# A change to a kernel

A Trainium2 kernel in raw Bass. Each change is traced through the code before it is run; then its result is given, and at the end why.

## The inputs

From the reference program:

~~~python
D_MODEL = 1024
BATCH = 1
SEQ = 512
DEPTH = 1
GRID_W = 64
CTX_LEN = 256
D_A = 1024
HEAD_A = 64
N_HEADS_A = D_A // HEAD_A
DECAY_LORA = 64
ICLR_LORA = 64
GATE_LORA = 128
N_DIR = 2
D_B = 512
POOL_WINDOWS = (2, 4, 8, 16)
POOL_GROUP = D_B // len(POOL_WINDOWS)
N_BRANCH = 2
PEER_HEADS = 8
PEER_NKEYS = 128
PEER_EXPERTS = PEER_NKEYS * PEER_NKEYS
PEER_QDIM = 256
PEER_HALF = PEER_QDIM // 2
PEER_TOPK = 16
PEER_BLOCK = 128
RMS_EPS = 1e-6
GN_EPS = 64e-5
L2_EPS = 1e-12
SHIFT_COLS = 3 * D_A + N_DIR * DECAY_LORA + N_DIR * ICLR_LORA + GATE_LORA
IN_COLS = SHIFT_COLS + D_B + N_BRANCH * D_MODEL
kernel_name = 'hybrid_rwkv7_pool_peer_dit_block'
_drawn_inputs = setup_inputs
def setup_inputs(seed: int = 0) -> dict:
    key = jax.random.key(seed)
    ks = list(jax.random.split(key, 32))
    L, D = DEPTH, D_MODEL
    def nrm(i, shape, scale):
        return jax.random.normal(ks[i], shape, jnp.float32) * scale
    return {
        'x': nrm(0, (BATCH, SEQ, D), 1.0),
        'c': nrm(1, (BATCH, D), 1.0),
        'ctx': nrm(2, (BATCH, CTX_LEN, D), 1.0),
        'c_ctx': nrm(3, (D,), 1.0),
        'w_mod': nrm(4, (L, D, 6 * D), 0.5 * D ** -0.5),
        'b_mod': nrm(5, (L, 6 * D), 0.02),
        'g_pre_mix': 1.0 + nrm(6, (L, D), 0.05),
        'g_post_mix': 1.0 + nrm(7, (L, D), 0.05),
        'g_pre_ffn': 1.0 + nrm(8, (L, D), 0.05),
        'g_post_ffn': 1.0 + nrm(9, (L, D), 0.05),
        'w_in': nrm(10, (L, D, IN_COLS), D ** -0.5),
        'b_gate': nrm(11, (L, N_BRANCH * D), 0.02),
        'mu_shift': jax.random.uniform(ks[12], (L, SHIFT_COLS), jnp.float32),
        'w0': jax.random.uniform(ks[13], (L, N_DIR, D_A), jnp.float32, -6.0, -1.0),
        'w2': nrm(14, (L, N_DIR, DECAY_LORA, D_A), 0.1 * DECAY_LORA ** -0.5),
        'a0': nrm(15, (L, N_DIR, D_A), 0.1),
        'a2': nrm(16, (L, N_DIR, ICLR_LORA, D_A), 0.1 * ICLR_LORA ** -0.5),
        'g2': nrm(17, (L, GATE_LORA, D_A), GATE_LORA ** -0.5),
        'k_k': 0.85 + nrm(18, (L, D_A), 0.05),
        'k_a': 1.0 + nrm(19, (L, D_A), 0.05),
        'r_k': nrm(20, (L, D_A), 0.1),
        'ln_x_w': 1.0 + nrm(21, (L, D_A), 0.05),
        'ln_x_b': nrm(22, (L, D_A), 0.02),
        'w_a_out': nrm(23, (L, D_A, D), D_A ** -0.5),
        'w_pool': nrm(24, (L, len(POOL_WINDOWS), POOL_GROUP, POOL_GROUP), POOL_GROUP ** -0.5),
        'pool_scale': 1.0 + nrm(25, (L, D_B), 0.05),
        'w_b_out': nrm(26, (L, D_B, D), D_B ** -0.5),
        'w_o': nrm(27, (L, D, D), D ** -0.5),
        'peer_wq': nrm(28, (L, D, PEER_HEADS * PEER_QDIM), D ** -0.5),
        'peer_keys': nrm(29, (L, PEER_HEADS, 2, PEER_NKEYS, PEER_HALF), PEER_HALF ** -0.5),
        'peer_u': nrm(30, (L, PEER_EXPERTS, D), D ** -0.5),
        'peer_v': nrm(31, (L, PEER_EXPERTS, D), D ** -0.5),
    }
def setup_inputs(seed=0):
    import zlib
    import numpy as np
    out = dict(_drawn_inputs(seed))
    spreads = {}
    factors = {'g_post_ffn': 3.79, 'b_gate': 3.617, 'w2': 5.135, 'ln_x_b': 3.492}
    for name, (base, spread) in spreads.items():
        noise = np.random.default_rng([zlib.crc32(name.encode()), seed]).standard_normal(out[name].shape)
        drawn = base * np.exp(spread * noise) if base else spread * noise
        out[name] = jnp.asarray(drawn.astype(out[name].dtype))
    for name, factor in factors.items():
        out[name] = (out[name] * factor).astype(out[name].dtype)
    return out
~~~

## The kernel

This version passes the check below. Parts that the changes do not touch are left out, as marked.

~~~python
import numpy as np
import concourse.bass as bass
from concourse import mybir
from contextlib import ExitStack
FP32 = mybir.dt.float32
F32R = mybir.dt.float32r
U32 = mybir.dt.uint32
ALU = mybir.AluOpType
ACT = mybir.ActivationFunctionType
AX = mybir.AxisListType
P = 128
D = 1024
KT = D // P
SEQ, CTX = 512, 256
T = CTX + SEQ
# ... lines 16 to 18 left out
NPAIR = D // P
NDIR = 2
# ... lines 21 to 25 left out
HB = 32
MODG = 12
GRID_W = 64
# ... lines 29 to 36 left out
GV_C, GV_CCTX, GV_BMOD = 0, 8, 16
GV_GPM, GV_GPOM, GV_GPF, GV_GPOF = 64, 72, 80, 88
# ... lines 39 to 49 left out
class Chain:
    def __init__(self, eng, sem):
        self.eng, self.sem, self.n = eng, sem, 0
    def loop(self):
        self.eng.sem_clear(self.sem)
        self.n = 0
    def __call__(self, ins):
        ins.then_inc(self.sem, 1)
        self.n += 1
        self.eng.wait_ge(self.sem, self.n)
def hold(eng, gate, sem, value):
    eng.wait_ge(sem, value)
    eng.sem_inc(gate, 1)
def split_mm(tensor, out, w_hi, w_lo, x_hi, x_lo, first, last):
# ... lines 64 to 70 stand in the diff
    ga_dram, gb_dram = (nc.dram_tensor(n, (NPAIR, P, SEQ), FP32, kind="Internal").ap() for n in ("ga_dram", "gb_dram"))
    rows_dram = nc.dram_tensor("rows_dram", (4, D), FP32, kind="Internal").ap()
    x2_dram, h2_dram = (nc.dram_tensor(n, (TT, P, D), FP32, kind="Internal").ap() for n in ("x2_dram", "h2_dram"))
    scores_dram = nc.dram_tensor("scores_dram", (TT - 1, P, 2 * HEADS * NKEYS), FP32, kind="Internal").ap()
# ... lines 75 to 78 left out
    top = ExitStack()
    with top:
        def sb(stack, name, shape, dt=FP32):
            return stack.enter_context(nc.sbuf_tensor(name, shape, dt))
        def sem(stack, name):
            if stack not in stage_sems:
                stage_sems[stack] = []
                stack.callback(release, stack)
            stage_sems[stack].append(nc.alloc_semaphore(name=name))
            return stage_sems[stack][-1]
        bank = [top.enter_context(nc.psum_tensor(f"bank{i}", [P, 512], FP32)) for i in range(8)]
# ... lines 90 to 96 stand in the diff
            ht_lo = sb(mid, "ht_lo", [P, KT, T], F32R)
            front(nc, sb, sem, locals())
            project(nc, sb, sem, locals())
            gates(nc, sb, sem, locals())
        invert(nc, sb, sem, locals())
        with ExitStack() as late, ExitStack() as split:
            wraw = sb(late, "wraw2", [P, 2, KT, P])
            wor = sb(late, "wor", [P, 2, D])
            gr = sb(late, "gr", [P, 2, 2, SEQ])
            xt = sb(late, "xt2", [P, 2, D])
            gt2b = sb(late, "gt2b", [P, D])
            o_hi = sb(split, "o_hi", [P, NPAIR, SEQ], F32R)
            o_lo = sb(split, "o_lo", [P, NPAIR, SEQ], F32R)
            s_wa, s_g, s_wo, s_x, s_wq = ([sem(late, f"{n}{b}_loaded") for b in range(2)] for n in ("wa", "gate", "wo", "x", "wq"))
            s_keys = sem(late, "keys_loaded")
            scan(nc, sb, sem, locals())
            with ExitStack() as st:
                mix(nc, st, sb, sem, locals())
# ... lines 115 to 122 stand in the diff
        xt = sb(st, "xt", [P, XT, D])
# ... lines 124 to 129 stand in the diff
        s_w = [sem(st, f"wmod{b}_loaded") for b in range(NB)]
        (s_gv, s_xc, s_xx, s_id, s_th, s_si, s_sc, s_mm, s_mr, s_col, s_mod, s_ssq, s_ms, s_std, s_rs, s_xs, s_t, s_xn, s_hf,
         s_hi, s_lo, s_ch) = (sem(st, n) for n in (
# ... lines 133 to 135 left out
        def lowered(dve, k):
            dve.wait_ge(s_hi, k + 1)
            dve.wait_ge(s_hf, 2 * k + 2)
            dve.tensor_tensor(ht_lo[:, k, :], hf[:, k % 2, :], ht_hi[:, k, :].bitcast(FP32), ALU.subtract).then_inc(s_lo, 1)
        groups = [(k, a, n) for k in range(KT) for a, n in ((0, 2), (2, 4))]
        with nc.Block() as block:
            @block.sync
            def _(sp):
                sp.dma_start(gv[:, :], g["gvec_in"]).then_inc(s_gv, 16)
                for b in range(NB):
                    sp.dma_start(wm[:, b, :, :], g["wmod"][b].rearrange("p (k n) -> p k n", k=KT)).then_inc(s_w[b], 16)
                    if b == 0:
                        sp.dma_start(xt[:, 0:2, :], g["ctx_in"].rearrange("o (t p) d -> p (o t) d", p=P)).then_inc(s_xc, 16)
# ... lines 149 to 184 left out
            def _(dve):
# ... lines 186 to 191 left out
                def row(b):
                    dve.wait_ge(s_mm, b + 1)
                    dve.tensor_copy(modrow[:, 512 * b:512 * b + 512], bank[b % 2][0:2, :]).then_inc(s_mr, 1)
# ... lines 195 to 202 left out
                bm = gv[:, GV_BMOD:GV_BMOD + 16]
# ... lines 204 to 220 left out
            def _(pe):
# ... lines 222 to 233 left out
                for i, (k, a, n) in enumerate(groups):
                    if i >= 5:
                        pe.wait_ge(s_xn, i - 4)
                    for t in range(n):
                        tr = pe.transpose(bank[3 + i % 5][:, t * P:t * P + P], xt[:, a + t, k * P:k * P + P], ident[:, :])
# ... lines 239 to 242 left out
                for m in range(16):
                    mm = pe.matmul(bank[2][:, 2 * m:2 * m + 2], modrow[0:2, m * P:m * P + P], ident[0:2, 0:2],
# ... lines 245 to 251 stand in the diff
    SEG = ((0, CTX), (CTX, SEQ))
    with ExitStack() as st:
# ... lines 254 to 260 left out
        zs = sb(st, "zs", [P, 2, 2, T])
        lin = sb(st, "lin", [P, 2, T])
# ... lines 263 to 269 stand in the diff
        rn = sb(st, "rn", [P, T])
        ksq = sb(st, "ksq", [P, T])
        tb = sb(st, "tbo", [P, SEQ])
# ... lines 273 to 278 stand in the diff
        vd = rec[:, RC_V:RC_EC].rearrange("p (d t) -> p d t", d=NDIR)
        ecr = rec[:, RC_EC:RC_BO].rearrange("p (d c) -> p d c", d=NDIR)
# ... lines 281 to 283 left out
        s_w = [sem(st, f"weights{k}_loaded") for k in range(3)]
        s_lw = [sem(st, f"lora_weights{k}_loaded") for k in range(2)]
        s_st = {f: sem(st, f"record_{f}_stored") for f in FIELDS}
        (s_pv, s_c, s_vec, s_hi, s_lo, s_z, s_zc, s_sh, s_zs, s_li, s_gi, s_l0, s_lt, s_af, s_ld, s_ex, s_sq, s_n2, s_mx, s_ln, s_rn,
         s_g, s_gc, s_l1, s_at, s_kf, s_vr, s_u, s_kk, s_bk, s_bm, s_bo, s_ec, s_r, s_a, s_k, s_t, s_b, s_ch) = (sem(st, n) for n in (
# ... lines 289 to 293 left out
        def col(j, v):
            return vva[:, j, v:v + 1]
# ... lines 296 to 309 left out
        with nc.Block() as block:
            @block.sync
            def _(sp):
                def weights(n):
# ... lines 314 to 317 left out
                    src = g["wlora_in"] if j is None else g["wpair_in"][j]
# ... lines 319 to 321 left out
                def lora_weights(j):
                    if j >= 2:
                        sp.wait_ge(s_l1, j - 1)
                    sp.dma_start(lw[:, j % 2, :, :], g["lora_in"][j].rearrange("p (q n) -> p q n", q=3)).then_inc(s_lw[j % 2], 16)
# ... lines 326 to 350 stand in the diff
                        sp.wait_ge(s_bo, j)
                        sp.wait_ge(s_ec, j)
# ... lines 353 to 358 stand in the diff
                    if j < NPAIR:
                        sp.wait_ge(s_zs, 3 * j + 6)
                        sp.wait_ge(s_vr, 2 * j + 2)
                        stored("v", j)
                    if j:
                        sp.wait_ge(s_b, 2 * j)
# ... lines 365 to 370 stand in the diff
            def _(pool):
                pool.memset(ex[:, :, :, 0:1], 1.0).then_inc(s_c, 1)
# ... lines 373 to 377 left out
            def _(act):
                def high(n):
# ... lines 380 to 384 left out
                    act.activation(wh[:, n % 2, :, :], wraw[:, n % 3, :, :], ACT.Copy).then_inc(s_hi, 1)
                def scaled(n):
                    act.wait_ge(s_z, n + 1)
                    for (a, m), b in zip(SEG, banks(n)):
                        act.activation(target(n)[:, a:a + m], b[:, 0:m], ACT.Copy, scale=shift_cols(n)[1]).then_inc(s_zc, 1)
# ... lines 390 to 401 left out
                def decays(j):
# ... lines 403 to 405 left out
                    for d in range(NDIR):
                        for (a, m), b in zip(SEG, (bank[4 + 2 * d], bank[5 + 2 * d])):
                            act.activation(dl[:, d, a:a + m], b[:, 0:m], ACT.Tanh, bias=col(j, HW + d), scale=0.5).then_inc(s_lt, 1)
                    for d in range(NDIR):
                        act.wait_ge(s_lt, 4 * j + 2 * d + 2)
                        act.activation(dl[:, d, :], dl[:, d, :], ACT.Identity, bias=hc[:, 0:1], scale=-0.5 * DECAY_C).then_inc(s_af, 1)
                def rnorm(j):
# ... lines 413 to 415 left out
                    act.activation(rn[:, :], rn[:, :], ACT.Exp, scale=-0.5).then_inc(s_rn, 1)
                def gate(j):
# ... lines 418 to 420 left out
                    act.activation(ga, bank[6][:, :], ACT.Copy).then_inc(s_gc, 1)
                def rates(j):
                    act.wait_ge(s_l1, j + 1)
                    for d in range(NDIR):
                        for (a, m), b in zip(SEG, (bank[4 + 2 * d], bank[5 + 2 * d])):
                            act.activation(al[:, j % 2, d, a:a + m], b[:, 0:m], ACT.Tanh, bias=col(j, HW + 2 + d),
# ... lines 427 to 433 stand in the diff
                    for a, m in SEG:
# ... lines 435 to 440 stand in the diff
                    high(n + 2)
                act.wait_ge(s_zs, 3)
                H, L = slice(64, P), slice(0, 64)
                for i, f in ((0, ACT.Tanh), (1, ACT.Copy)):
# ... lines 445 to 447 left out
                act.activation(gin[:, :], target(2)[:, CTX:T], ACT.Tanh, scale=0.5).then_inc(s_gi, 1)
# ... lines 449 to 452 left out
                for j in range(NPAIR):
# ... lines 454 to 468 left out
                    scaled(3 * j + 5)
                    high(3 * j + 7)
# ... lines 471 to 476 stand in the diff
                def low(n):
                    if n >= NT:
# ... lines 479 to 482 left out
                def shift(n):
                    z, (half, _) = target(n), shift_cols(n)
                    for i, ((a, m), b) in enumerate(zip(SEG, banks(n))):
                        dve.wait_ge(s_zc, 2 * n + i + 1)
# ... lines 487 to 509 left out
                def unit(j):
# ... lines 511 to 513 left out
                    dve.scalar_tensor_tensor(uk[:, :], zs[:, j % 2, 1, :], col(j, KK), rn[:, :], ALU.mult, ALU.mult).then_inc(s_u, 1)
                def keys(j):
                    k = zs[:, j % 2, 1, :]
# ... lines 517 to 528 stand in the diff
                        dve.wait_ge(s_st["r"], 16 * j)
                    for d in range(NDIR):
                        dve.wait_ge(s_ex, 4 * j + 2 * d + 1)
                        for i, (C, view) in enumerate(parts(d)):
                            ins = dve.tensor_tensor(rr[:, d, C, :], view(zs[:, j % 2, 0, :]), ex[:, d, C, 1:CHUNK + 1], ALU.mult)
                            ins.then_inc(s_r, 1) if i + 1 == len(parts(d)) else ch(ins)
                def keys_out(j):
                    if j:
# ... lines 537 to 543 stand in the diff
                        dve.wait_ge(s_st["o"], 16 * j)
                    dve.tensor_tensor(bo, bank[7][:, :], vd[:, 0, CTX:T], ALU.mult).then_inc(s_bo, 1)
# ... lines 546 to 554 left out
                def addition(j):
                    for d in range(NDIR):
                        for C, view in parts(d):
                            o = chunks(al[:, j % 2, d, :])[:, C, :]
                            dve.scalar_tensor_tensor(o, o, 1.0, view(uk), ALU.add, ALU.mult).then_inc(s_t, 1)
                    if j:
                        dve.wait_ge(s_st["b"], 16 * j)
                    for d in range(NDIR):
# ... lines 563 to 568 stand in the diff
                dve.sem_inc(s_vec, 1)
                low(0)
                low(1)
                dve.wait_ge(s_pv, 16)
                for dst, src, m, o in ((HMU, slice(PV_MU, PV_MU + 3), 0.5, 0.0), (OMU, slice(PV_MU, PV_MU + 3), -1.0, 1.0),
                                       (HW, slice(PV_W0, PV_W0 + 4), 0.5, 0.0), (HKA, slice(PV_KA, PV_KA + 1), 0.5, 0.0),
                                       (OKA, slice(PV_KA, PV_KA + 1), -0.5, 1.0), (HRK, slice(PV_RK, PV_RK + 1), 0.5, 0.0)):
                    n = src.stop - src.start
# ... lines 577 to 582 stand in the diff
                    low(n + 2)
                dve.wait_ge(s_gi, 1)
                dve.tensor_scalar(gin[:, :], gin[:, :], 0.5, 0.5, ALU.mult, ALU.add).then_inc(s_gi, 1)
                for j in range(NPAIR + 1):
# ... lines 587 to 607 stand in the diff
            @block.tensor
            def _(pe):
# ... lines 610 to 624 left out
                def bonus(j):
                    pe.wait_ge(s_bk, j + 1)
                    pe.matmul(bank[7][:, :], blk[:, :], tb[:, :], start=True, stop=True).then_inc(s_bm, 1)
                for n in range(3):
                    product(n)
                for j in range(NPAIR):
# ... lines 631 to 651 left out
                    if j:
                        pe.wait_ge(s_bo, j)
# ... lines 654 to 659 stand in the diff
    PAD = max(WINDOWS) // 2
    PR, PC = ROWS + 2 * PAD, GRID_W + 2 * PAD
    NZ = NW + 2 * NPAIR
    with ExitStack() as st:
# ... lines 664 to 678 left out
        tb = sb(st, "tb", [P, NPAIR, SEQ])
# ... lines 680 to 701 left out
        with nc.Block() as block:
# ... lines 703 to 720 left out
            def _(pool):
# ... lines 722 to 727 left out
                def ch(ins):
                    nonlocal done
                    done += 1
                    ins.then_inc(s_cp, 1)
                    pool.wait_ge(s_cp, done)
                pool.wait_ge(s_ic, 16)
                for q, w in enumerate(WINDOWS):
# ... lines 735 to 744 left out
                    C = slice(PAD, PAD + GRID_W)
# ... lines 746 to 829 left out
            def _(pe):
# ... lines 831 to 847 left out
                for j in range(NPAIR):
# ... lines 849 to 851 left out
                    for k in range(NW):
                        mm = split_mm(pe, bank[4 + j % 2][:, :], wbh[:, j % 2, k, :], wbl[:, j % 2, k, :], p_hi[:, k, :],
# ... lines 854 to 862 stand in the diff
        ab = sb(st, "ab", [P, 2, 2, NDIR, NC, CHUNK])
        ts = sb(st, "ts", [P, 2, NG, NE, 2, CHUNK])
        gt0, gt1 = (sb(st, f"gt{b}", [NU, 4, HB, HB]) for b in range(2))
        gt = (gt0, gt1)
        gz = sb(st, "gz", [NU, 4, HB, HB])
        gm = sb(st, "gm", [NU, 4, HB * HB // 4])
        eye = sb(st, "eye", [NU, HB, HB])
# ... lines 870 to 883 stand in the diff
                                 "x12_copied", "x_stored", "dve_chain_i", "x_regrouped"))
        gy = [a[:, :, :, :].rearrange("u k s t -> u (k s t)").rearrange("u (s k t) -> u s k t", s=HB, k=4) for a in gt]
        flat = lambda a: a.rearrange("p j e h t -> p (j e h) t")
        quarter = lambda p, b: slice(64 * p + HB * b, 64 * p + HB * b + HB)
        with nc.Block() as block:
# ... lines 889 to 904 left out
            def _(sp):
                def stored(b):
# ... lines 907 to 933 stand in the diff
                def products(b):
                    for i in range(NG):
                        j = NG * b + i
                        for r, (e0, n) in enumerate(((0, 8), (8, 4))):
                            for h in range(2):
                                act.wait_ge(s_t, 4 * j + 2 * r + h + 1)
                                act.activation(ts[:, b, i, e0:e0 + n, h, :], bank[2 * r + h][:, 0:n * CHUNK].rearrange(
                                    "p (e t) -> p e t", e=n), ACT.Copy).then_inc(s_tc, 1)
                def turned_in(b):
                    for n in range(16):
                        act.wait_ge(s_ri, 16 * b + n + 1)
                        k, t = n // 8, 4 * (n % 8)
                        act.activation(gt[b][:, :, :, t:t + 4].rearrange("u (p k) s t -> u k t p s", p=2)[:, k, :, :, :],
                                       bank[4 + n % 4][0:NU, :].rearrange("u (t p k s) -> u k t p s", t=4, p=2, k=2)[:, k, :, :, :],
                                       ACT.Copy).then_inc(s_ric, 1)
                def turned_out(b):
                    if b:
                        act.wait_ge(s_xs, 16 * NG)
                    for n in range(8):
                        act.wait_ge(s_rx, 8 * b + n + 1)
                        for k in range(2):
                            act.activation(xb[:, :, HB * k + 4 * n:HB * k + 4 * n + 4].rearrange("p u t -> p t u"),
                                           bank[n % 4][:, 0:4 * NU].rearrange("p (t u) -> p t u", t=4), ACT.Copy,
                                           scale=mb[:, k:k + 1]).then_inc(s_rxc, 1)
                    for n in range(8):
                        act.wait_ge(s_rt, 8 * b + n + 1)
                        act.activation(xy[:, :, 4 * n:4 * n + 4].rearrange("p u s -> p s u"),
                                       bank[4 + n % 4][:, 0:4 * NU].rearrange("p (s u) -> p s u", s=4), ACT.Copy).then_inc(s_rtc, 1)
                def combined(b):
                    for r in range(6):
                        act.wait_ge(s_y, 6 * b + r + 1)
                        for p in range(2):
                            act.activation(xy[quarter(p, 1), 16 * r:16 * r + 16, :], bank[r % 4][quarter(p, 1), :].rearrange(
                                "p (u t) -> p u t", t=HB), ACT.Copy).then_inc(s_yc, 1)
                    for r in range(6):
                        act.wait_ge(s_z, 6 * b + r + 1)
# ... lines 970 to 1008 stand in the diff
                        dve.wait_ge(s_gy, b)
                        dve.wait_ge(s_rx, 8 * b)
                    ch(dve.tensor_copy(gz[:, :, :, :], eye[:, :, :].unsqueeze(1).broadcast_to((NU, 4, HB, HB))))
                    dve.wait_ge(s_ric, 16 * b + 16)
                    for u in range(HB - 1):
                        n, m = u + 1, HB - 1 - u
                        o = gm[:, :, 0:n * m].rearrange("u k (s t) -> u k s t", s=n)
# ... lines 1016 to 1023 stand in the diff
            def _(pe):
                def products(b):
                    for i in range(NG):
                        j = NG * b + i
                        pe.wait_ge(s_ab[j % 2], 32 * (j // 2) + 32)
                        for r, (e0, n) in enumerate(((0, 8), (8, 4))):
# ... lines 1030 to 1039 left out
                def turned_in(b):
                    pe.wait_ge(s_tc, 4 * NG * b + 4 * NG)
                    for n in range(16):
                        if 16 * b + n >= 4:
                            pe.wait_ge(s_ric, 16 * b + n - 3)
# ... lines 1045 to 1047 left out
                def turned_out(b):
                    pe.wait_ge(s_inv, b + 1)
                    pe.wait_ge(s_tc, 4 * NPAIR)
                    if b:
                        pe.wait_ge(s_yc, 12)
                        pe.wait_ge(s_zc, 12)
                    for n in range(8):
                        if n >= 4:
                            pe.wait_ge(s_rxc, 16 * b + 2 * (n - 3))
                        for i in range(4):
                            mm = pe.transpose(bank[n % 4][:, i * NU:i * NU + NU], gz[:, :, :, 4 * n + i].rearrange("u k s -> u (k s)"),
# ... lines 1059 to 1067 stand in the diff
                        for i in range(4):
                            mm = pe.transpose(bank[4 + n % 4][:, i * NU:i * NU + NU], gy[b][:, 4 * n + i, :, :].rearrange("u k t -> u (k t)"),
                                              ident[0:NU, 0:NU])
                        mm.then_inc(s_rt, 1)
                def combined(b):
# ... lines 1073 to 1083 left out
                    pe.wait_ge(s_ric, 32)
                    for r in range(6):
                        pe.wait_ge(s_yc, 12 * b + 2 * (r + 1))
                        if r >= 4:
                            pe.wait_ge(s_zc, 12 * b + 2 * (r - 3))
                        for u in range(16):
                            for p in range(2):
# ... lines 1091 to 1128 stand in the diff
    ident, bank, o_hi, o_lo, record, x_dram = (g[k] for k in ("ident", "bank", "o_hi", "o_lo", "record", "x_dram"))
    XC = NC - CC
# ... lines 1131 to 1575 left out
def mix(nc, st, sb, sem, g):
    bank, ident, o_hi, o_lo, wraw, wor, gr, xt, gt2b, x2_dram, h2_dram, ga_dram, gb_dram, rows_dram = (g[k] for k in (
# ... lines 1578 to 1598 left out
    with nc.Block() as block:
# ... lines 1600 to 1630 left out
        def _(act):
# ... lines 1632 to 1655 left out
            for t in range(TT):
                for n in range(2):
# ... lines 1658 to 1660 left out
                    act.activation(junk[:, 0:512], bank[2 + 2 * (t % 2) + n][:, :], ACT.Square,
                                   accum_out=rs[:, t, n:n + 1]).then_inc(s_sq, 1)
# ... lines 1663 to 1737 left out
        def _(pe):
# ... lines 1739 to 1757 left out
            for t in range(TT):
                for n in range(2):
                    if t >= 2:
                        pe.wait_ge(s_hx, 2 * (t - 2) + n + 1)
                    C = slice(512 * n, 512 * n + 512)
# ... lines 1763 to 1772 left out
        self.sc = sb(st, "sc_", [P, SCR, 2, NKEYS])
# ... lines 1774 to 1785 left out
        self.kf = sb(st, "kf2", [P, 2, TOPK])
# ... lines 1787 to 1826 left out
def peer(nc, st, sb, sem, g):
    bank, ident, h2h, h2l, wr, wor, gr, xt, gt2b, x2_dram, h2_dram, scores_dram = (g[k] for k in (
# ... lines 1829 to 1878 left out
    with nc.Block() as block:
# ... lines 1880 to 2000 left out
        def _(dve):
# ... lines 2002 to 2026 left out
            def dots(s, q):
# ... lines 2028 to 2030 left out
                for k in range(GR * q, GR * q + GR):
# ... lines 2032 to 2035 left out
                    dve.scalar_tensor_tensor(junk[:, :], ring(i)[:, 0:D], 1.0, hc[:, t % 2, :], ALU.mult, ALU.mult,
                                             accum_out=dt[:, k:k + 1]).then_inc(s_ud, 1)
# ... lines 2038 to 2047 left out
            def result(t):
# ... lines 2049 to 2052 left out
                for n in range(2):
                    C = slice(512 * n, 512 * n + 512)
# ... lines 2055 to 2146 left out
def _pack(a):
    i = {k: np.asarray(v) for k, v in a.items()}
    w_in, w_mod = i["w_in"][0], i["w_mod"][0]
    shift = 3 * D + 3 * P
    gvec = np.concatenate([_cols(i["c"][0]), _cols(i["c_ctx"]), _cols(i["b_mod"][0]), _cols(i["g_pre_mix"][0]),
# ... lines 2152 to 2156 left out
    lora = np.stack([i["w2"][0].reshape(P, NPAIR, P), i["a2"][0].reshape(P, NPAIR, P), i["g2"][0].reshape(P, NPAIR, P)])
# ... lines 2158 to 2160 left out
    for w in WINDOWS:
        r, c = half // GRID_W, half % GRID_W
        n = (np.minimum(r + w // 2, ROWS) - np.maximum(r - w // 2, 0)) * (
# ... lines 2164 to 2171 stand in the diff
        "lora_in": lora.transpose(2, 1, 0, 3).reshape(NPAIR, P, 3 * P),
        "wz_in": np.stack(_tiles(w_in, [shift + q * P for q in range(4)]) + [
            t for j in range(NPAIR) for t in _tiles(w_in, [shift + 512 + j * P, shift + 512 + D + j * P])]),
        "wpool_in": i["w_pool"][0].transpose(1, 0, 2),
        "invcnt_in": np.array(inv, dtype=np.float32),
        "wb_in": np.stack(_tiles(wb, [j * P for j in range(NPAIR)])).reshape(NPAIR, P, 4, P).transpose(1, 0, 2, 3),
# ... lines 2178 to 2196 left out
~~~

## The check

Each version is built for the chip and then run in the instruction-level simulator with its race detector on. The run must end, and the outputs must be finite and agree with the reference within bounds. A version can fail by a data race, a semaphore race, a deadlock, NaN or inf, wrong values, a read of memory that it has not written, or a refusal by the build. The simulator fills memory that was never written with NaN and refuses most reads of bytes that still belong to an earlier tile.

## Change 1, to the kernel above

~~~diff
--- before.py
+++ after.py
@@ -64,7 +64,7 @@
     tensor.matmul(out, w_hi, x_hi, start=first, stop=False)
     tensor.matmul(out, w_hi, x_lo, start=False, stop=False)
     return tensor.matmul(out, w_lo, x_hi, start=False, stop=last)
-def build(nc, x, ctx_in, gvec_in, wmod, wlora_in, wpair_in, pvec_in, lora_in, wz_in, wpool_in,
+def build(nc, x, ctx_in, c_in, gvec_in, wmod, wrow_in, wlora_in, wpair_in, pvec_in, lora_in, wz_in, wpool_in,
           invcnt_in, wb_in, wa_in, wo_in, wq_in, keys_in, uv_in, out):
     record = nc.dram_tensor("pair_record", (NPAIR, P, RC_N), FP32, kind="Internal").ap()
     x_dram = nc.dram_tensor("x_dram", (NPAIR, P, XN), FP32, kind="Internal").ap()
@@ -90,7 +90,6 @@
         ident = sb(top, "ident", [P, P])
         gv = sb(top, "gv", [P, GV_N])
         mod = sb(top, "mod", [P, 16, 2])
-        sc = sb(top, "sc", [P, KT, 2])
         blk = sb(top, "blk", [P, P])
         with ExitStack() as mid:
             ht_hi = sb(mid, "ht_hi", [P, KT, T], F32R)
@@ -115,8 +114,8 @@
             with ExitStack() as st:
                 peer(nc, st, sb, sem, locals())
 def front(nc, sb, sem, g):
-    gv, mod, sc, ident, blk, bank, ht_hi, ht_lo = (g[k] for k in (
-        "gv", "mod", "sc", "ident", "blk", "bank", "ht_hi", "ht_lo"))
+    gv, mod, ident, blk, bank, ht_hi, ht_lo = (g[k] for k in (
+        "gv", "mod", "ident", "blk", "bank", "ht_hi", "ht_lo"))
     NB = 4
     with ExitStack() as st:
         wm = sb(st, "wm", [P, NB, KT, 512])
@@ -124,6 +123,7 @@
         xn = sb(st, "xn", [P, KT, T])
         hf = sb(st, "hf", [P, 2, T])
         modrow = sb(st, "modrow", [2, NB * 512])
+        sc = sb(st, "sc", [P, KT, 2])
         th = sb(st, "th", [P, 16])
         sq = sb(st, "sq", [P, D])
         rs = sb(st, "rs", [P, XT])
@@ -245,7 +245,9 @@
                                    start=True, stop=True)
                 mm.then_inc(s_col, 1)
 def project(nc, sb, sem, g):
-    gv, blk, bank, ht_hi, ht_lo, record = (g[k] for k in ("gv", "blk", "bank", "ht_hi", "ht_lo", "record"))
+    gv, ident, blk, bank, ht_hi, ht_lo, record, rows_dram = (g[k] for k in (
+        "gv", "ident", "blk", "bank", "ht_hi", "ht_lo", "record", "rows_dram"))
+    NM, MR = 4 * KT, 3
     ORDER = (1, 0, 2)
     NT = 3 + 3 * NPAIR
     HMU, OMU, HW, HKA, OKA, HRK, KK = 0, 3, 6, 10, 11, 12, 13
@@ -263,7 +265,7 @@
         gin = sb(st, "gin", [P, SEQ])
         dl = sb(st, "dl", [P, NDIR, T])
         al = sb(st, "al", [P, 2, NDIR, T])
-        kf = sb(st, "kf", [P, 2, NDIR, T])
+        kf = sb(st, "kf", [P, NDIR, T])
         ex = sb(st, "ex", [P, NDIR, NC, CHUNK + 1])
         ei = sb(st, "ei", [P, NDIR, T])
         uk = sb(st, "uk", [P, T])
@@ -273,6 +275,15 @@
         hc = sb(st, "hcol", [P, 1])
         cm = sb(st, "cm", [P, NC, CHUNK])
         rec = sb(st, "rec", [P, RC_N])
+        wt = sb(st, "wt", [P, MR, D])
+        cond = sb(st, "cond", [P, D])
+        silu = sb(st, "silu", [P, D])
+        mc = sb(st, "mod_dots", [P, NM])
+        colv = sb(st, "colv", [P, 4, KT])
+        rw = sb(st, "rw", [NM, P])
+        s_wt = [sem(st, f"row_weights{k}_loaded") for k in range(MR)]
+        s_cb, s_cth, s_si, s_dot, s_cv, s_ct, s_rw, s_rst = (sem(st, n) for n in (
+            "cond_loaded", "cond_tanh", "cond_ready", "mod_dot", "columns_scaled", "mod_columns_turned", "rows_copied", "rows_stored"))
         chunks = lambda a: a.rearrange("p (c s) -> p c s", s=CHUNK)
         rr, ra, rk, rb = (rec[:, o:o + NDIR * T].rearrange("p (d c s) -> p d c s", d=NDIR, c=NC)
                           for o in (RC_R, RC_A, RC_K, RC_B))
@@ -326,25 +337,37 @@
                 def stored(f, j):
                     a, b = FIELDS[f]
                     sp.dma_start(record[j, :, a:b], rec[:, a:b]).then_inc(s_st[f], 16)
+                def row_weights(m):
+                    if m >= NM:
+                        return
+                    if m >= MR:
+                        sp.wait_ge(s_dot, m - MR + 1)
+                    sp.dma_start(wt[:, m % MR, :], g["wrow_in"][m]).then_inc(s_wt[m % MR], 16)
                 weights(0)
                 weights(1)
                 weights(2)
+                sp.dma_start(cond[:, :], g["c_in"].broadcast_to((P, D))).then_inc(s_cb, 16)
                 sp.dma_start(pva[:, :, :], g["pvec_in"].rearrange("j p v -> p j v")).then_inc(s_pv, 16)
                 lora_weights(0)
                 lora_weights(1)
                 for n in range(3, 8):
                     weights(n)
+                for m in range(MR):
+                    row_weights(m)
                 for j in range(NPAIR + 1):
                     if j + 1 < NPAIR:
                         weights(3 * j + 8)
+                    row_weights(4 * j + 3)
                     if j:
                         sp.wait_ge(s_r, 2 * j)
                         stored("r", j - 1)
+                    row_weights(4 * j + 4)
                     if j < NPAIR:
                         sp.wait_ge(s_gc, j + 1)
                         stored("g", j)
                     if j + 2 < NPAIR:
                         weights(3 * j + 9)
+                    row_weights(4 * j + 5)
                     if j:
                         sp.wait_ge(s_k, 2 * j)
                         stored("k", j - 1)
@@ -353,6 +376,7 @@
                         stored("o", j - 1)
                     if j + 2 < NPAIR:
                         weights(3 * j + 10)
+                    row_weights(4 * j + 6)
                     if j:
                         sp.wait_ge(s_a, 2 * j)
                         stored("a", j - 1)
@@ -365,6 +389,9 @@
                         stored("b", j - 1)
                     if j + 2 < NPAIR:
                         lora_weights(j + 2)
+                sp.wait_ge(s_rw, 1)
+                sp.dma_start(rows_dram.rearrange("v (k p) -> (v k) p", p=P), rw[:, :]).then_inc(s_rst, 16)
+                sp.wait_ge(s_rst, 16)
                 for f in FIELDS:
                     sp.wait_ge(s_st[f], 16 * NPAIR)
             @block.gpsimd
@@ -427,7 +454,9 @@
                                            scale=0.5).then_inc(s_at, 1)
                     for d in range(NDIR):
                         act.wait_ge(s_at, 4 * j + 2 * d + 2)
-                        act.activation(kf[:, j % 2, d, :], al[:, j % 2, d, :], ACT.Identity, bias=col(j, OKA),
+                        if j:
+                            act.wait_ge(s_k, 2 * j)
+                        act.activation(kf[:, d, :], al[:, j % 2, d, :], ACT.Identity, bias=col(j, OKA),
                                        scale=col(j, HKA)).then_inc(s_kf, 1)
                 def turned(j):
                     act.wait_ge(s_zs, 3 * j + 6)
@@ -435,6 +464,8 @@
                         act.activation(vd[:, 1, a:a + m], vd[:, 0, a:a + m][:, ::-1], ACT.Copy).then_inc(s_vr, 1)
                 high(0)
                 high(1)
+                act.wait_ge(s_cb, 16)
+                act.activation(silu[:, :], cond[:, :], ACT.Tanh, scale=0.5).then_inc(s_cth, 1)
                 act.wait_ge(s_vec, 1)
                 for n in range(3):
                     scaled(n)
@@ -471,6 +502,8 @@
                     rates(j)
                     turned(j)
                 exps(NPAIR - 1)
+                act.wait_ge(s_ct, 1)
+                act.activation(rw[:, :], bank[6][0:NM, 0:P], ACT.Copy).then_inc(s_rw, 1)
             @block.vector
             def _(dve):
                 ch = Chain(dve, s_ch)
@@ -517,12 +550,12 @@
                     for d in range(NDIR):
                         dve.wait_ge(s_kf, 2 * j + d + 1)
                         for C, view in parts(d):
-                            o = chunks(kf[:, j % 2, d, :])[:, C, :]
+                            o = chunks(kf[:, d, :])[:, C, :]
                             dve.tensor_tensor(o, o, view(k), ALU.mult).then_inc(s_kk, 1)
                     dve.wait_ge(s_kk, 3 * j + 3)
                     if j:
                         dve.wait_ge(s_bm, j)
-                    ch(dve.tensor_tensor(tb[:, :], kf[:, j % 2, 0, CTX:T], kf[:, j % 2, 1, CTX:T][:, ::-1], ALU.add))
+                    ch(dve.tensor_tensor(tb[:, :], kf[:, 0, CTX:T], kf[:, 1, CTX:T][:, ::-1], ALU.add))
                     dve.scalar_tensor_tensor(tb[:, :], tb[:, :], col(j, HRK), zs[:, j % 2, 0, CTX:T], ALU.mult, ALU.mult).then_inc(s_bk, 1)
                 def queries(j):
                     if j:
@@ -537,7 +570,7 @@
                         dve.wait_ge(s_st["k"], 16 * j)
                     for d in range(NDIR):
                         dve.wait_ge(s_ex, 4 * j + 2 * d + 2)
-                        dve.tensor_tensor(rk[:, d, :, :], chunks(kf[:, j % 2, d, :]), chunks(ei[:, d, :]), ALU.mult).then_inc(s_k, 1)
+                        dve.tensor_tensor(rk[:, d, :, :], chunks(kf[:, d, :]), chunks(ei[:, d, :]), ALU.mult).then_inc(s_k, 1)
                 def bonus(j):
                     dve.wait_ge(s_bm, j + 1)
                     if j:
@@ -563,6 +596,22 @@
                         dve.wait_ge(s_t, 3 * j + 1 + 2 * d)
                         dve.scalar_tensor_tensor(rb[:, d, :, :], chunks(al[:, j % 2, d, :]), 0.5, chunks(ei[:, d, :]), ALU.mult,
                                                  ALU.mult).then_inc(s_b, 1)
+                def dot(m):
+                    if m >= NM:
+                        return
+                    dve.wait_ge(s_wt[m % MR], 16 * (m // MR) + 16)
+                    if m:
+                        dve.wait_ge(s_dot, m)
+                    dve.scalar_tensor_tensor(cond[:, :], wt[:, m % MR, :], 0.5, silu[:, :], ALU.mult, ALU.mult,
+                                             accum_out=mc[:, m:m + 1]).then_inc(s_dot, 1)
+                def columns():
+                    dve.wait_ge(s_dot, NM)
+                    for v, q in enumerate((0, 2, 1, 3)):
+                        o = GV_BMOD + 16 + 8 * q
+                        ch(dve.tensor_tensor(colv[:, v, :], mc[:, 8 * q:8 * q + 8], gv[:, o:o + 8], ALU.add))
+                    ch(dve.tensor_tensor(colv[:, 0, :], colv[:, 0, :], gv[:, GV_GPOM:GV_GPOM + 8], ALU.mult))
+                    ch(dve.scalar_tensor_tensor(colv[:, 1, :], colv[:, 1, :], 1.0, gv[:, GV_GPF:GV_GPF + 8], ALU.add, ALU.mult))
+                    dve.tensor_tensor(colv[:, 3, :], colv[:, 3, :], gv[:, GV_GPOF:GV_GPOF + 8], ALU.mult).then_inc(s_cv, 1)
                 mu = gv[:, GV_MUL:GV_MUL + 3]
                 ch(dve.tensor_scalar(vl[:, 0:3], mu, 0.5, None, ALU.mult))
                 ch(dve.tensor_scalar(vl[:, 3:6], mu, -1.0, 1.0, ALU.mult, ALU.add))
@@ -577,6 +626,9 @@
                     ch(dve.tensor_scalar(vva[:, :, dst:dst + n], pva[:, :, src], m, o, ALU.mult, ALU.add))
                 ch(dve.tensor_copy(vva[:, :, KK:KK + 1], pva[:, :, PV_KK:PV_KK + 1]))
                 dve.sem_inc(s_vec, 1)
+                dve.wait_ge(s_cth, 1)
+                dve.scalar_tensor_tensor(silu[:, :], silu[:, :], 1.0, cond[:, :], ALU.add, ALU.mult).then_inc(s_si, 1)
+                dve.wait_ge(s_si, 1)
                 dve.wait_ge(s_c, 4)
                 for n in range(3):
                     shift(n)
@@ -587,21 +639,27 @@
                     if j < NPAIR:
                         shift(3 * j + 3)
                         low(3 * j + 5)
+                    dot(4 * j)
                     if j:
                         unit(j - 1)
                         keys(j - 1)
                         queries(j - 1)
+                    dot(4 * j + 1)
                     if j < NPAIR:
                         summed(j)
                         shift(3 * j + 4)
                         low(3 * j + 6)
                         bounded(j)
+                    dot(4 * j + 2)
                     if j:
                         keys_out(j - 1)
                         bonus(j - 1)
                     if j < NPAIR:
                         shift(3 * j + 5)
                         low(3 * j + 7)
+                    dot(4 * j + 3)
+                    if j == NPAIR:
+                        columns()
                     if j:
                         removal(j - 1)
                         addition(j - 1)
@@ -654,6 +712,8 @@
                     lora(j, 1, s_l1)
                 pe.wait_ge(s_at, 4 * NPAIR)
                 bonus(NPAIR - 1)
+                pe.wait_ge(s_cv, 1)
+                pe.transpose(bank[6][0:NM, 0:P], colv[:, :, :].rearrange("p v k -> p (v k)"), ident[:, :]).then_inc(s_ct, 1)
 def gates(nc, sb, sem, g):
     gv, bank, ht_hi, ht_lo, ga_dram, gb_dram = (g[k] for k in ("gv", "bank", "ht_hi", "ht_lo", "ga_dram", "gb_dram"))
     NW = len(WINDOWS)
@@ -854,9 +914,7 @@
                                       p_lo[:, k, :], k == 0, k == NW - 1)
                     mm.then_inc(s_yb, 1)
 def invert(nc, sb, sem, g):
-    ident, bank, record, x_dram, gv, sc, rows_dram = (g[k] for k in (
-        "ident", "bank", "record", "x_dram", "gv", "sc", "rows_dram"))
-    NR, EARLY = MODG - 4, 2
+    ident, bank, record, x_dram = (g[k] for k in ("ident", "bank", "record", "x_dram"))
     NG = 4
     NU = NG * NE * 2
     with ExitStack() as st:
@@ -870,14 +928,7 @@
         xb = sb(st, "xb", [P, NU, CHUNK])
         xy = sb(st, "xy", [P, NU, HB])
         mb = sb(st, "mb", [P, 2])
-        wm = sb(st, "wm2", [P, 2, KT // 2, 512])
-        rowv = sb(st, "rowv", [1, 2, 512])
-        colv = sb(st, "colv", [P, 4, KT])
-        rw = sb(st, "rw", [4 * KT, P])
         s_ab = [sem(st, f"ab{b}_loaded") for b in range(2)]
-        s_wm = [sem(st, f"row_weights{b}_loaded") for b in range(2)]
-        s_rp, s_rwc, s_col, s_cv, s_ct, s_rw, s_rs = (sem(st, n) for n in (
-            "row_product", "row_copied", "columns_made", "columns_scaled", "mod_columns_turned", "rows_copied", "rows_stored"))
         (s_c, s_t, s_tc, s_ri, s_ric, s_inv, s_rx, s_rxc, s_rt, s_rtc, s_y, s_yc, s_z, s_zc, s_xs, s_ch, s_gy) = (
             sem(st, n) for n in ("consts_i", "t_product", "t_copied", "t_turned", "t_turned_copied", "inverted",
                                  "x_turned", "x_copied", "xt_turned", "xt_copied", "y12_product", "y12_copied", "x12_product",
@@ -907,27 +958,14 @@
                     sp.wait_ge(s_zc, 12 * b + 12)
                     for i in range(NG):
                         sp.dma_start(x_dram[NG * b + i], xb[:, NE * 2 * i:NE * 2 * i + NE * 2, :].rearrange("p u t -> p (u t)")).then_inc(s_xs, 16)
-                def halves(n):
-                    for i in range(2):
-                        if n:
-                            sp.wait_ge(s_rp, 2 * n - 1 + i)
-                        sp.dma_start(wm[:, i, :, :], g["wmod"][4 + n][:, i * 2048:i * 2048 + 2048].rearrange(
-                            "p (k n) -> p k n", k=KT // 2)).then_inc(s_wm[i], 16)
                 for j in range(NPAIR):
                     if j >= 2:
                         sp.wait_ge(s_t, 4 * (j - 1))
                     for i, o in enumerate((RC_A, RC_B)):
                         sp.dma_start(ab[:, j % 2, i, :, :, :], record[j, :, o:o + NDIR * T].rearrange(
                             "p (d c s) -> p d c s", d=NDIR, c=NC)).then_inc(s_ab[j % 2], 16)
-                for n in range(EARLY + 1):
-                    halves(n)
                 stored(0)
-                for n in range(EARLY + 1, NR):
-                    halves(n)
-                sp.wait_ge(s_rw, 1)
-                sp.dma_start(rows_dram.rearrange("v (k p) -> (v k) p", p=P), rw[:, :]).then_inc(s_rs, 16)
                 stored(1)
-                sp.wait_ge(s_rs, 16)
                 sp.wait_ge(s_xs, 16 * NPAIR)
             @block.scalar
             def _(act):
@@ -970,39 +1008,18 @@
                         for p in range(2):
                             act.activation(xb[quarter(p, 0), 16 * r:16 * r + 16, HB:CHUNK], bank[4 + r % 4][quarter(p, 0), :].rearrange(
                                 "p (u t) -> p u t", t=HB), ACT.Copy).then_inc(s_zc, 1)
-                def row(n):
-                    act.wait_ge(s_rp, 2 * n + 2)
-                    if n >= 2:
-                        act.wait_ge(s_col, n - 1)
-                    act.activation(rowv[:, n % 2, :], bank[4 + n % 2][0:1, :], ACT.Copy).then_inc(s_rwc, 1)
                 act.wait_ge(s_c, 7)
                 products(0)
                 turned_in(0)
                 products(1)
                 turned_in(1)
-                for n in range(EARLY):
-                    row(n)
                 turned_out(0)
                 combined(0)
-                for n in range(EARLY, NR):
-                    row(n)
-                act.wait_ge(s_ct, 1)
-                act.activation(rw[:, :], bank[7][0:4 * KT, 0:P], ACT.Copy).then_inc(s_rw, 1)
                 turned_out(1)
                 combined(1)
             @block.vector
             def _(dve):
                 ch = Chain(dve, s_ch)
-                def columns():
-                    dve.wait_ge(s_col, NR)
-                    col = lambda v: bank[6][:, 8 * v:8 * v + 8]
-                    bm = lambda v: gv[:, GV_BMOD + 16 + 8 * v:GV_BMOD + 24 + 8 * v]
-                    for v, q in enumerate((0, 2, 1, 3)):
-                        ch(dve.tensor_tensor(colv[:, v, :], col(q), bm(q), ALU.add))
-                    ch(dve.tensor_tensor(colv[:, 0, :], colv[:, 0, :], gv[:, GV_GPOM:GV_GPOM + 8], ALU.mult))
-                    ch(dve.scalar_tensor_tensor(colv[:, 1, :], colv[:, 1, :], 1.0, gv[:, GV_GPF:GV_GPF + 8], ALU.add, ALU.mult))
-                    ch(dve.tensor_tensor(colv[:, 3, :], colv[:, 3, :], gv[:, GV_GPOF:GV_GPOF + 8], ALU.mult))
-                    dve.sem_inc(s_cv, 1)
                 dve.wait_ge(s_c, 7)
                 for b in range(2):
                     if b:
@@ -1016,8 +1033,6 @@
                         ch(dve.tensor_tensor(o, gz[:, :, 0:n, u:u + 1].broadcast_to((NU, 4, n, m)),
                                              gt[b][:, :, u:u + 1, n:HB].broadcast_to((NU, 4, n, m)), ALU.mult))
                         ch(dve.tensor_tensor(gz[:, :, 0:n, n:HB], gz[:, :, 0:n, n:HB], o, ALU.add))
-                        if b and u == HB - 10:
-                            columns()
                     dve.sem_inc(s_inv, 1)
                     dve.tensor_copy(gy[b], gz[:, :, :, :].rearrange("u k s t -> u s k t")).then_inc(s_gy, 1)
             @block.tensor
@@ -1059,9 +1074,6 @@
                                               ident[0:NU, 0:NU])
                         mm.then_inc(s_rx, 1)
                     pe.wait_ge(s_gy, b + 1)
-                    pe.wait_ge(s_rwc, NR if b else EARLY)
-                    if b:
-                        pe.wait_ge(s_rw, 1)
                     for n in range(8):
                         if n >= 4:
                             pe.wait_ge(s_rtc, 8 * b + n - 3)
@@ -1091,38 +1103,12 @@
                                 mm = pe.matmul(bank[4 + r % 4][quarter(p, 0), HB * u:HB * u + HB], xy[quarter(p, 1), 16 * r + u, :],
                                                xb[quarter(p, 1), 16 * r + u, HB:CHUNK], start=True, stop=True)
                         mm.then_inc(s_z, 1)
-                def row(n):
-                    for i in range(2):
-                        pe.wait_ge(s_wm[i], 16 * n + 16)
-                        if i == 0 and n >= 2:
-                            pe.wait_ge(s_rwc, n - 1)
-                        for k in range(KT // 2):
-                            c = KT // 2 * i + k
-                            mm = pe.matmul(bank[4 + n % 2][0:1, :], sc[:, c, 0:1], wm[:, i, k, :], start=c == 0, stop=c == KT - 1)
-                        mm.then_inc(s_rp, 1)
-                def column(n):
-                    pe.wait_ge(s_rwc, n + 1)
-                    for i in range(4):
-                        mm = pe.matmul(bank[6][:, 4 * n + i:4 * n + i + 1], rowv[:, n % 2, i * P:i * P + P], ident[0:1, 0:1],
-                                       start=True, stop=True)
-                    mm.then_inc(s_col, 1)
                 products(0)
                 turned_in(0)
                 products(1)
                 turned_in(1)
-                pe.wait_ge(s_ric, 32)
-                for n in range(EARLY):
-                    row(n)
                 turned_out(0)
                 combined(0)
-                pe.wait_ge(s_zc, 12)
-                column(0)
-                for n in range(EARLY, NR):
-                    row(n)
-                    column(n - 1)
-                column(NR - 1)
-                pe.wait_ge(s_cv, 1)
-                pe.transpose(bank[7][0:4 * KT, 0:P], colv[:, :, :].rearrange("p v k -> p (v k)"), ident[:, :]).then_inc(s_ct, 1)
                 turned_out(1)
                 combined(1)
 def scan(nc, sb, sem, g):
@@ -2164,8 +2150,9 @@
             np.minimum(c + w // 2, GRID_W) - np.maximum(c - w // 2, 0))
         inv.append(1.0 / n)
     return {
-        "x": i["x"], "ctx_in": i["ctx"], "gvec_in": gvec,
-        "wmod": w_mod.reshape(KT, P, MODG, 512).transpose(2, 1, 0, 3).reshape(MODG, P, KT * 512),
+        "x": i["x"], "ctx_in": i["ctx"], "c_in": i["c"], "gvec_in": gvec,
+        "wmod": w_mod[:, :2 * D].reshape(KT, P, 4, 512).transpose(2, 1, 0, 3).reshape(4, P, KT * 512),
+        "wrow_in": w_mod[:, 2 * D:].T.reshape(4 * KT, P, D),
         "wlora_in": np.concatenate(_tiles(w_in, [3 * D + q * P for q in range(3)]), axis=1),
         "wpair_in": np.stack([np.concatenate(_tiles(w_in, [q * D + j * P for q in range(3)]), axis=1) for j in range(NPAIR)]),
         "pvec_in": np.stack(rows).transpose(1, 2, 0),
~~~

### Trace

1. Hunks in order.
- `build` gains `c_in` and `wrow_in`. `sc` moves from `top` to front's stack.
- `project` takes `ident` and `rows_dram`; `NM=32`, `MR=3`. `kf` drops its double buffer.
- New tensors are `wt`, `cond`, `silu`, `mc`, `colv` and `rw`, with eleven semaphores.
- SP gains `row_weights`, the `cond` load and the store of `rw`.
- ACT `rates` waits on `s_k` before writing `kf`, and ACT gains a Tanh and the bank 6 copy.
- DVE gains `silu`, `dot` and `columns`. PE gains a transpose into bank 6.
- `invert` loses `row`, `column`, `columns`, `halves` and their waits.
- `_pack` cuts `wmod` to 4 groups and adds `wrow_in`.

2. Does project still fit?
- Named by the code: ht_hi+ht_lo 49152, zs 12288, lin 6144, gin 2048, dl 6144, al 12288, kf 6144, ei 6144, uk/rn/ksq 9216, tb 2048. Running sum 111616.
- With CHUNK 64 and NC 12 (the 64-wide split of 768): ex 6240, cm 3072. Record fields 4·1536+512+1536+24+512 = 8728 words = 34912. Sum 155840.
- Partly unseen weights, inferred from use: wraw 12288, wh 8192, wl 8192, lw 3072. Sum 187584.
- New: wt 12288, cond 4096, silu 4096, mc 128, colv 128, rw 512 = 21248. Sum 208832.
- ident, blk and mod give 1152; gv about 500; pva, vva, vl and hc about 850. Total about 211330, against about 208 KiB usable by the Trainium skill's SBUF page. It fits by about 1.5 KiB, with the declarations of lines 254-260 unseen. Keeping the old `kf` would have exceeded the limit.

3. Is single `kf` safe? `rates(j)` waits `s_k >= 2*j`. `keys_out(j-1)` makes the count 2j, two per pair. At j=1 the wait is 2, at j=7 it is 14. The other readers, the in-place products and the `tb` add, finish earlier: `s_kk` is waited and the add goes through `ch`. No old reader remains.

4. Can that wait lock? `keys_out(j-1)` sits in DVE trip j before `shift(3*j+5)`. It needs `s_ex` of pair j-1 and `s_st["k"]` of pair j-2. PE's `wait_ge(s_bo, j)` appears before `lora(j, 1, s_l1)`, and `rates(j)` waits `s_l1`; `bonus(j-1)` follows `keys_out(j-1)` on DVE. ACT was already held that long, so no new cycle arises here. The exact place of `exps(j-1)` is left out.

5. `wt` ring. Load m waits `s_dot >= m-2`, so dot m-3 has finished. Dot m waits `16*(m//3)+16`: m=0 gives 16, m=3 gives 32, m=31 gives 176. Slot 1 receives m=1,4,...,31, eleven loads, 176. Each slot has one load in flight, since the next needs the previous dot. SP issues 0-2, then 4j+3..4j+6; j=7 issues 31 and the rest return. All 32 are covered.

6. Does SP block something DVE needs?
- `row_weights(4j+3)` waits dot 4j, which follows only `shift(3j+3)` and `low(3j+5)`; their weights are already issued.
- `row_weights(4j+4)` waits dot 4j+1, just after `queries(j-1)`, whose `s_st["r"]` wait is for pair j-2, stored one trip earlier.
- `row_weights(4j+5)` waits dot 4j+2, after `bounded(j)`.
- `row_weights(4j+6)` waits dot 4j+3, after `bonus(j-1)` and `shift(3j+5)`; their stores (k and o of j-2, v of j-1) were issued in trip j-1.
- Dots 4j to 4j+2 use loads issued in SP trip j-1, and 4j+3 is issued at the head of trip j. No cycle appears in the printed lines.

7. `silu`. `cond` is loaded on `s_cb`, ACT makes tanh(c/2), DVE waits `s_cth`, forms (tanh+1)·c, then waits `s_si`. `dot` multiplies by 0.5, giving silu·w. `dot` overwrites `cond` as scratch, after both readers; `s_dot >= m` orders successive overwrites. SBUF operands are all legal and the accumulate form matches peer's.

8. Layout. `w_mod[:, 2D:].T.reshape(32, P, D)` puts output column 128m+p at partition p of `wrow_in[m]`. `mc[:, 8q:8q+8]` is group q, and its bias starts at `GV_BMOD+16+8q`. Order (0,2,1,3) and the three scalings match the removed code. Transposed row 8v+k becomes `rows_dram[v]`, block k. `wmod` keeps the first 2048 columns, four groups, matching front's `NB = 4`. Values agree.

9. Bank 6 transpose. PE passed `s_at >= 32`, so ACT has read the last lora results there. The last bonus uses bank 7. `s_cv` comes from the last `colv` operation, and the others were waited by `ch`. ACT then waits `s_ct`; SP waits `s_rw` and then `s_rst`. `columns` needs no later PE work, so the tail ends.

10. Removed waits in `invert`. Is anything else guarded by `pe.wait_ge(s_ric, 32)`? Banks 4-7 hold `turned_in(1)` n=12..15, read by ACT as `s_ric` 29..32. `turned_out(0)` writes `bank[4 + n % 4]` with no `s_ric` wait; `s_gy >= 1` rests only on `s_ric` 16. However, the first loop's n=7 waits `s_rxc >= 8`. ACT issues those copies after all of `turned_in(1)`, and the Trainium skill describes ScalarE as strict FIFO.

11. Is FIFO enough for that? The later copy must itself wait `s_rx`, and eight such copies must complete before PE continues. On an in-order pipeline the older bank reads have ended. The skill gives no explicit completion guarantee for ScalarE like the one for matmuls, so a detector counting only directly signalled completions could object. This remains the weakest edge.

12. The second half. `turned_out(1)` waits `s_yc` and `s_zc` 12, which free all eight banks; the dropped `s_rwc`/`s_rw` waits guarded only removed work. `xb` reuse still waits `s_xs`.

13. Weighing. Space is tight but fits, the rings and values close, and no cycle was found. The riskiest access is PE's write of banks 4-7 in `turned_out(0)`, closed by `pe.wait_ge(s_rxc, 16 * b + 2 * (n - 3))` through ACT order. The forecast is a pass; a race there is the leading alternative, then lack of space.

Verdict before the run: it passes the check (chance of passing: 73 in 100).

### Result

The version passed the check. It also gave the right result on a Trainium2 chip.

## Why change 1 passed

A near version deadlocked:

~~~text
DeadlockException: Deadlock detected!
simulate(): machine quiescent with 5 timeline(s) still parked — deadlock:
  Core 0: DVE waits for SP, SP waits for DVE.
  Core 0: DVE is stuck at I-1315 (EventSemaphore, just before kernel.py:605): row_weights0_loaded (Sem100) is 16 and must be >= 32. SP I-422 (DMACopy, kernel.py:345) would add 16, but SP is stuck at it; 8 more instructions would add to it.
  Core 0: SP is stuck at I-422 (DMACopy, kernel.py:345): mod_dot (Sem106) is 3 and must be >= 4. DVE I-1316 (TensorScalarPtr, kernel.py:605) would add 1, but comes 1 instruction after I-1315, where DVE is stuck; 28 more instructions would add to it.
[cut]
~~~

From that version to this one:

~~~diff
--- before.py
+++ after.py
@@ -358,9 +358,9 @@
                     if j + 1 < NPAIR:
                         weights(3 * j + 8)
-                    row_weights(4 * j + 4)
+                    row_weights(4 * j + 3)
                     if j:
                         sp.wait_ge(s_r, 2 * j)
                         stored("r", j - 1)
-                    row_weights(4 * j + 5)
+                    row_weights(4 * j + 4)
                     if j < NPAIR:
                         sp.wait_ge(s_gc, j + 1)
@@ -368,5 +368,5 @@
                     if j + 2 < NPAIR:
                         weights(3 * j + 9)
-                    row_weights(4 * j + 6)
+                    row_weights(4 * j + 5)
                     if j:
                         sp.wait_ge(s_k, 2 * j)
@@ -377,5 +377,5 @@
                     if j + 2 < NPAIR:
                         weights(3 * j + 10)
-                    row_weights(4 * j + 7)
+                    row_weights(4 * j + 6)
                     if j:
                         sp.wait_ge(s_a, 2 * j)
~~~

The easiest place to break was the three-slot `wt` ring. SP loads it with `row_weights(m)`, and `dot(m)` reads it on DVE. By the code, load m waits `s_dot` >= m - 2, and dot m waits for `16 * (m // MR) + 16` on its slot, so every index must be loaded, in order.

The first loop issues 0, 1 and 2. The passing calls start at `row_weights(4 * j + 3)` and end at `row_weights(4 * j + 6)`. They give 3 to 30 for j = 0 to 6, and 31 at j = 7; later ones return.

The near version called 4j + 4 to 4j + 7, so load 3 was never issued. After loads 4 and 5, load 6 waits `mod_dot` >= 4, where SP stuck at I-422. Dot 3 needs the second load of slot 0, where DVE stuck at I-1315: `row_weights0_loaded` is 16 and must be >= 32. The counts fit: without load 3, slot 0 has 8 loads after load 6, and 28 dots follow dot 3.

The new placement also keeps each load's wait behind a dot that DVE can reach: load 4j + 6 waits dot 4j + 3, whose own load stands at the head of the same SP trip.

The trace in hindsight. Steps 5 and 6 decided it: step 5 found that "All 32 are covered", the property the near version lacks, and step 6 followed SP and DVE against each other. Step 2's total, about 211330 of about 212,800 bytes, rests on unseen declarations and inferred sizes; the build's acceptance settles that it fits. Step 4 left the place of `exps(j-1)` open, and the finished run settles that no deadlock lies there. Steps 10 and 11 left the edge through ACT order into banks 4 to 7; the race detector raised nothing, and the chip run gave the right result, which is not proof of an ordering guarantee on the chip.

To carry over. When a load stream is interleaved by hand into another engine's loop, list the indices issued by the preload and the first trips, and check that none is skipped and that each slot wait counts exactly those loads.
